# A change to a kernel

A Trainium2 kernel in raw Bass. Each change is traced through the code before it is run; then its result is given, and at the end why.

## The inputs

From the reference program:

~~~python
D_MODEL = 1024
BATCH = 1
SEQ = 512
DEPTH = 1
CTX_LEN = 256
GRID_W = 64
EPS = 1e-6
N_ATTN_HEADS = 8
ATTN_DH = 64
ATTN_DV = 2 * ATTN_DH
ATTN_QK_DIM = N_ATTN_HEADS * 2 * ATTN_DH
ATTN_V_DIM = N_ATTN_HEADS * ATTN_DV
ATTN_SCALE = ATTN_DH ** -0.5
ATTN_QBLOCK = 128
ROPE_THETA = 10000.0
ROPE_AXIS_DIM = ATTN_DH // 2
D_SSD = D_MODEL
SSD_HEADDIM = 64
SSD_HEADS = D_SSD // SSD_HEADDIM
SSD_GROUPS = 4
SSD_HPG = SSD_HEADS // SSD_GROUPS
SSD_STATE = 128
SSD_CONV_W = 3
SSD_CHUNK = 64
XBC_DIM = D_SSD + 2 * SSD_GROUPS * SSD_STATE
IN_SPLITS = (ATTN_QK_DIM, 2 * ATTN_QK_DIM, 2 * ATTN_QK_DIM + ATTN_V_DIM, 2 * ATTN_QK_DIM + ATTN_V_DIM + D_SSD, 2 * ATTN_QK_DIM + ATTN_V_DIM + D_SSD + XBC_DIM, 2 * ATTN_QK_DIM + ATTN_V_DIM + D_SSD + XBC_DIM + 2 * SSD_HEADS)
IN_COLS = IN_SPLITS[-1] + 2 * D_MODEL
N_EXPERTS = 64
EXPERT_FF = 256
SHARED_FF = 256
TOP_K = 8
N_EXPERT_GROUPS = 8
TOPK_GROUPS = 4
ROUTED_SCALE = 2.5
MOE_BLOCK = 128
DEPTH_2 = 2
HEAD_DIM = 64
def setup_inputs(seed=0):
    out = dict(first_inputs(seed))
    for name, value in second_inputs(seed + 1).items():
        if name != "x":
            out[name + "_2"] = value
    return out
def setup_inputs(seed=0):
    import zlib
    import numpy as np
    out = dict(_drawn_inputs(seed))
    spreads = {}
    factors = {'lam_k2': 2.92, 'd_skip': 2.817, 'conv_b_2': 4.95}
    for name, (base, spread) in spreads.items():
        noise = np.random.default_rng([zlib.crc32(name.encode()), seed]).standard_normal(out[name].shape)
        drawn = base * np.exp(spread * noise) if base else spread * noise
        out[name] = jnp.asarray(drawn.astype(out[name].dtype))
    for name, factor in factors.items():
        out[name] = (out[name] * factor).astype(out[name].dtype)
    return out
~~~

## The kernel

This version passes the check below. Parts that the changes do not touch are left out, as marked.

~~~python
import numpy as np
import concourse.bass as bass
from concourse import mybir
from contextlib import ExitStack
F32 = mybir.dt.float32
ACT = mybir.ActivationFunctionType
ALU = mybir.AluOpType
AX = mybir.AxisListType.X
P = 128
D = 1024
KD = D // P
SEQ = 512
NT = SEQ // P
# ... lines 14 to 16 left out
GW = 512
SLOTS = 2
F32R = mybir.dt.float32r
RAW_SLOTS, PART = 4, 2048
class Link:
    def __init__(self, sem):
        self.sem, self.n = sem, 0
# ... lines 24 to 29 left out
        self.buf, self.landed, self.used = buf, landed, used
# ... lines 31 to 40 left out
        self.ps = ctx.enter_context(nc.psum_tensor("banks", [P, 8, GW], F32))
        self.x = self.sb(ctx, "x_tok", [P, NT, D])
        self.hT = self.sb(ctx, "hT", [P, KD, SEQ])
        self.ident = self.sb(ctx, "ident", [P, P])
        self.vlink = Link(self.sem("vector_step"))
# ... lines 46 to 52 left out
        self.split = SplitRing(self)
        self.half = self.sb(ctx, "minus_half", [P, 8])
        self.sems = []
    def sb(self, ctx, name, shape, dt=F32):
        self.uid += 1
        start = (self.nc.sbuf_base + 31) // 32 * 32
        tensor = ctx.enter_context(self.nc.sbuf_tensor(f"{name}_{self.uid}", shape, dt))
        self.placed[id(tensor)] = (tensor, name, start, shape)
        return tensor
    def rounded(self, tensor):
        _, name, start, shape = self.placed[id(tensor)]
        self.uid += 1
        return self.nc.alloc_sbuf_tensor_at(f"{name}_r_{self.uid}", shape, F32R, offset=start)
    def sem(self, name):
        self.uid += 1
        s = self.nc.alloc_semaphore(f"{name}_{self.uid}")
        self.sems.append(s)
        return s
# ... lines 71 to 74 left out
def cols(ap, c0, n=GW):
    return ap[:, c0:c0 + n].rearrange("(k p) n -> p k n", p=P)
# ... lines 77 to 98 left out
    ins = c.nc.tensor.matmul(out, lhs, rhs, start=start, stop=stop)
# ... lines 100 to 107 left out
        self.landed = [c.sem(f"raw_landed{i}") for i in range(RAW_SLOTS)]
# ... lines 109 to 113 left out
    def buffers(self, c, s, spare=()):
        bufs = list(spare) + [c.sb(s, f"weight_part{i}", [P, PART], F32R)[:] for i in range(4 - len(spare))]
        self.parts = [bufs[0:2], bufs[2:4]]
    def ahead(self, sp, tiles):
        self.load(sp, tiles[:RAW_SLOTS])
        self.early = len(tiles[:RAW_SLOTS])
# ... lines 120 to 159 left out
        rounded = c.sem("values_rounded")
        block = s.enter_context(nc.Block())
        @block.scalar
        def _(act):
            for high, _, values in pairs:
                nc.scalar.activation(high, values, ACT.Copy).then_inc(rounded, 1)
        @block.vector
        def _(dve):
            for n, (high, low, values) in enumerate(pairs):
                dve.wait_ge(rounded, n + 1)
                nc.vector.tensor_tensor(low, values, high.bitcast(F32), ALU.subtract)
# ... lines 171 to 173 left out
    ins = c.nc.tensor.matmul(out, lhs[0], rhs[0], start=start, stop=False)
    if c.split.owed:
        c.split.owed = False
# ... lines 177 to 186 left out
        summed = c.sem("nt_summed")
# ... lines 188 to 190 left out
        turned = c.sem("nt_turned")
        taken_v = c.sem("nt_taken_v")
        taken_a = c.sem("nt_taken_a")
        block = s.enter_context(nc.Block())
        if ahead:
            @block.sync
            def _(sp):
                ahead(sp)
# ... lines 199 to 212 left out
        def _(pool):
            pool.wait_ge(meaned, 1)
            nc.gpsimd.tensor_tensor(rs[:], rs[:], c.half[:, 0:nt], ALU.pow).then_inc(rooted, 1)
# ... lines 216 to 252 left out
def plain_transpose(c, src, nt, nk, dst, gain, ahead=None):
    nc = c.nc
    with ExitStack() as s:
        turned = c.sem("pt_turned")
        taken_v = c.sem("pt_taken_v")
        taken_a = c.sem("pt_taken_a")
        block = s.enter_context(nc.Block())
        if ahead:
            @block.sync
            def _(sp):
                c.split.ahead(sp, ahead)
        @block.scalar
        def _(act):
            for t in range(nt):
                act.wait_ge(turned, 2 * t + 2)
                for k in range(4, nk):
                    last = nc.scalar.activation(dst(k, t), turned_block(c, t, k, None), ACT.Copy, scale=gain(k) if gain else 1.0)
                last.then_inc(taken_a, 1)
# ... lines 271 to 292 left out
def residual_tiles(w, K):
    return [[(min(4, K - g), GW, w[g * P:min(g + 4, K) * P, hf * GW:(hf + 1) * GW].rearrange("(k p) n -> p k n", p=P))]
            for g in range(0, K, 4) for hf in range(2)]
def project_residual(c, w, K, lhs, gain_b, pair=None, f=None, spare=()):
# ... lines 297 to 299 left out
    with ExitStack() as s:
# ... lines 301 to 310 left out
        summed = c.sem("pr_summed")
        copied = c.sem("pr_copied")
        meaned = c.sem("pr_meaned")
        rooted = c.sem("pr_rooted")
        block = s.enter_context(nc.Block())
# ... lines 316 to 319 left out
        def _(sp):
            c.split.load(sp, residual_tiles(w, K))
# ... lines 322 to 341 left out
        def _(act):
# ... lines 343 to 353 left out
            for i in range(2 * NT):
# ... lines 355 to 358 left out
                nc.scalar.activation(sq, f[:, t, hf * GW:(hf + 1) * GW], ACT.Square,
                                     accum_out=ss[:, t, hf:hf + 1]).then_inc(summed, 1)
        @block.gpsimd
        def _(pool):
            pool.wait_ge(meaned, 1)
            nc.gpsimd.tensor_tensor(rs[:], rs[:], c.half[:, 0:NT], ALU.pow).then_inc(rooted, 1)
# ... lines 365 to 389 left out
KA = A_W // P
B_HEADS = 16
DH = 64
FF = 2816
KF = FF // P
FT = 256
def attention(c, units):
    nc = c.nc
    U = len(units)
    with ExitStack() as s:
        pr = c.sb(s, "probs", [P, 3, SEQ])
        prT = c.sb(s, "probsT", [P, 2, NT, P])
        nm = c.sb(s, "minus_max", [P, 3])
        scored = c.sem("at_scored")
        maxed = c.sem("at_maxed")
        biased = c.sem("at_biased")
        expd = c.sem("at_exp")
        turned = c.sem("at_turned")
        copied = c.sem("at_copied")
        summed = c.sem("at_summed")
        left = c.sem("at_left")
        block = s.enter_context(nc.Block())
        def scores(i):
            return c.ps[:, (0, 1, 6)[i % 3]]
        @block.tensor
        def _(pe):
            for i in range(U + 3):
                if i < U:
                    u = units[i]
                    W = u["W"]
                    if i >= 3:
                        pe.wait_ge(expd, i - 2)
                    adds = u["adds"]
# ... lines 423 to 447 left out
        def _(act):
            for i in range(U):
# ... lines 450 to 453 left out
                nc.scalar.activation(pr[:, i % 3, 0:u["W"]], scores(i)[:, 0:u["W"]], ACT.Exp, bias=nm[:, i % 3:i % 3 + 1],
                                     scale=DH ** -0.5, accum_out=u["l"]).then_inc(expd, 1)
        @block.vector
        def _(dve):
            for i in range(U + 3):
                if i < U:
# ... lines 460 to 463 left out
                    if i >= 3:
                        dve.wait_ge(expd, i - 2)
                    nc.vector.tensor_scalar(nm[:, i % 3:i % 3 + 1], u["m"], -DH ** -0.5, None, ALU.mult).then_inc(biased, 1)
                if 0 <= i - 2 < U:
                    j = i - 2
                    u = units[j]
                    dve.wait_ge(turned, j + 1)
                    if j >= 2:
                        dve.wait_ge(summed, j - 1)
                    nc.vector.tensor_copy(prT[:, j % 2, 0:u["W"] // P], c.ps[:, 2 + j % 2, 0:u["W"]]).then_inc(copied, 1)
                if 0 <= i - 3 < U:
                    j = i - 3
                    dve.wait_ge(summed, j + 1)
                    nc.vector.tensor_copy(units[j]["out"], c.ps[:, 4 + j % 2, 0:DH]).then_inc(left, 1)
def project_heads(c, jobs, src, ahead=None, given=None, spare=(), scratch=None):
# ... lines 479 to 483 left out
    with ExitStack() as s:
# ... lines 485 to 494 left out
        left = c.sem("ph_left")
# ... lines 496 to 499 left out
        block = s.enter_context(nc.Block())
        @block.sync
        def _(sp):
            c.split.load(sp, [tile for tile, _ in jobs])
            if ahead:
                c.split.ahead(sp, ahead)
        @block.tensor
        def _(pe):
# ... lines 508 to 518 left out
            for _, ws in jobs:
                slot = c.split.take(pe)
                for w in ws:
                    if i >= 4:
                        pe.wait_ge(rawed if works[i - 4][1]["rope"] else left, place[i - 4] + 1)
# ... lines 524 to 537 left out
        def _(act):
            for x in pieces:
                nc.scalar.activation(parts[0][:, 4 * x:4 * x + 4], src[:, 4 * x:4 * x + 4], ACT.Copy).then_inc(src_high, 1)
            c.split.high(c, act)
            r = 0
            for i, (job, w) in enumerate(works):
                if i == first_of[job] and job + 1 < len(jobs):
                    c.split.high(c, act)
                act.wait_ge(done, i + 1)
                n = w["n"]
                bank = c.ps[0:w["m"], i % 4, 0:n]
                if w["rope"]:
                    if r >= 2:
                        act.wait_ge(roped, r - 1)
# ... lines 552 to 558 stand in the diff
                dve.wait_ge(src_high, x + 1)
                nc.vector.tensor_tensor(parts[1][:, 4 * x:4 * x + 4], src[:, 4 * x:4 * x + 4], parts[0][:, 4 * x:4 * x + 4].bitcast(F32), ALU.subtract).then_inc(src_low, 1)
            c.split.low(c, dve)
            r = -1
            for i, (job, w) in enumerate(works):
                if i == first_of[job] and job + 1 < len(jobs):
                    c.split.low(c, dve)
                if not w["rope"]:
# ... lines 567 to 569 left out
                cos, sin, _ = w["rope"]
# ... lines 571 to 579 left out
def ffn_up(c, w_up, conv, bias, gT, parts, ahead):
    nc = c.nc
    with ExitStack() as s:
# ... lines 583 to 593 left out
        block = s.enter_context(nc.Block())
        @block.sync
        def _(sp):
            c.split.load(sp, up_tiles(w_up))
            c.split.ahead(sp, ahead)
# ... lines 599 to 610 left out
        def _(act):
            for x in range(2):
                nc.scalar.activation(parts[0][:, 4 * x:4 * x + 4], c.hT[:, 4 * x:4 * x + 4], ACT.Copy).then_inc(src_high, 1)
            c.split.high(c, act)
            for f in range(KF + 1):
                if f + 1 < KF:
                    c.split.high(c, act)
                if f < KF:
                    for v in range(2):
# ... lines 620 to 623 left out
                        nc.scalar.activation(a[:, f % 2, v], c.ps[:, 2 * (f % 4) + v], ACT.Identity, scale=conv[:, 2, ch:ch + 1],
                                             bias=bias[:, ch:ch + 1]).then_inc(begun, 1)
# ... lines 626 to 630 left out
        def _(dve):
            for x in range(2):
                dve.wait_ge(src_high, x + 1)
                nc.vector.tensor_tensor(parts[1][:, 4 * x:4 * x + 4], c.hT[:, 4 * x:4 * x + 4], parts[0][:, 4 * x:4 * x + 4].bitcast(F32), ALU.subtract).then_inc(src_low, 1)
            c.split.low(c, dve)
            for f in range(KF + 1):
# ... lines 637 to 643 left out
                                                       a[:, f % 2, v, 1:], ALU.mult, ALU.add).then_inc(middle, 1)
                    for v in range(2):
                        ch = v * KF + f
                        dve.wait_ge(middle, 2 * f + v + 1)
                        nc.vector.scalar_tensor_tensor(a[:, f % 2, v, 2:], c.ps[:, 2 * (f % 4) + v, 0:SEQ - 2], conv[:, 0, ch:ch + 1],
                                                       a[:, f % 2, v, 2:], ALU.mult, ALU.add).then_inc(convd, 1)
                if f:
                    u = f - 1
# ... lines 652 to 657 stand in the diff
    with ExitStack() as s2:
        gcol = c.sb(s2, "gain_columns", [P, 5, KD])
        got = c.sem("constants_landed")
        with ExitStack() as s:
            block = s.enter_context(nc.Block())
            @block.sync
            def _(sp):
# ... lines 665 to 676 left out
        def col(i):
            return lambda k: gcol[:, i, k:k + 1]
        def plain(k, tile):
            return c.hT[:, k, tile * P:(tile + 1) * P]
        def ffn(l):
            with ExitStack() as s:
                gT = c.sb(s, "gated", [P, KF, SEQ])
                conv = c.sb(s, "taps", [P, 3, 2 * KF])
                bias = c.sb(s, "conv_bias", [P, 2 * KF])
                landed = c.sem("taps_landed")
                def ahead(sp):
                    for j in range(3):
                        sp.dma_start(conv[:, j], t["conv_w_2"][l, j].rearrange("(k p) -> p k", p=P), allow_slow_non_contiguous=True).then_inc(landed, 16)
                    sp.dma_start(bias[:], t["conv_b_2"][l].rearrange("(k p) -> p k", p=P), allow_slow_non_contiguous=True).then_inc(landed, 16)
                    c.split.ahead(sp, up_tiles(t["w_up_2"][l]))
                    sp.wait_ge(landed, 64)
# ... lines 693 to 696 left out
        with ExitStack() as s:
            o = c.sb(s, "heads_out", [P, NT, A_W])
            with ExitStack() as sa:
                qT = c.sb(sa, "qT", [P, KA, SEQ])
                kT = c.sb(sa, "kT", [P, KA, SEQ])
                v = c.sb(sa, "v", [P, NT, A_W])
                rope = c.sb(sa, "rope", [P, 2, SEQ])
# ... lines 704 to 706 left out
                m = c.sb(sa, "maxima", [P, NT, A_HEADS])
                l = c.sb(sa, "sums", [P, NT, A_HEADS])
                landed = c.sem("masks_landed")
                def ahead(sp):
                    c.split.ahead(sp, [[(KD, FT, cols(t["w_qkv_a_2"][0], n * FT, FT))] for n in range(RAW_SLOTS)])
                    sp.dma_start(rope[:], t["rope2"].rearrange("a p n -> p a n")).then_inc(landed, 16)
# ... lines 713 to 732 left out
                units = []
                for cc in range(4):
                    for h in range(A_HEADS):
                        p0 = DH * (h % 2)
                        g = h // 4
                        keys = slice(0, SEQ) if g == 0 else slice(cc * P, (cc + 1) * P)
                        units.append(dict(
                            W=SEQ if g == 0 else P, q=qT[p0:p0 + DH, h // 2, cc * P:(cc + 1) * P], k=kT[p0:p0 + DH, h // 2, keys],
                            adds=[(c.ident[:], band[:, cc] if g == 0 else diag[:, g - 1], 0)],
# ... lines 742 to 744 left out
                with ExitStack() as b:
                    lse = c.sb(b, "lse", [P, NT, A_HEADS])
                    top = c.sb(b, "top", [P, NT, 4])
                    ready = c.sem("alpha_ready")
                    block = b.enter_context(nc.Block())
                    @block.scalar
                    def _(act):
                        nc.scalar.activation(lse[:], l[:], ACT.Ln).then_inc(ready, 1)
                        act.wait_ge(ready, 2)
                        nc.scalar.activation(lse[:], lse[:], ACT.Exp).then_inc(ready, 1)
                    @block.vector
                    def _(dve):
                        g = lambda i: lse[:, :, 4 * i:4 * i + 4]
                        L = lambda ins: c.vlink(dve, ins)
                        dve.wait_ge(ready, 1)
# ... lines 760 to 764 left out
                        nc.vector.tensor_tensor(g(2), g(2), top[:], ALU.subtract).then_inc(ready, 1)
                        dve.wait_ge(ready, 3)
                        L(nc.vector.tensor_tensor(top[:], g(0), g(1), ALU.add))
                        L(nc.vector.tensor_tensor(top[:], top[:], g(2), ALU.add))
                        L(nc.vector.reciprocal(top[:], top[:]))
                        L(nc.vector.reciprocal(l[:], l[:]))
# ... lines 771 to 773 left out
                        for cc in range(4):
                            oc = o[:, cc].rearrange("p (h d) -> p h d", d=DH)
                            nc.vector.tensor_tensor(oc, oc, lse[:, cc].unsqueeze(2).to_broadcast([P, A_HEADS, DH]), ALU.mult)
            oT = c.sb(s, "oT", [P, KA, SEQ])
            plain_transpose(c, lambda tile: o[:, tile], NT, KA,
                            lambda k, cc: oT[:, k].rearrange("p (u c) -> p u c", c=4)[:, :, cc], None,
                            ahead=residual_tiles(t["w_o_a_2"][0], KA))
# ... lines 781 to 882 stand in the diff
    i = np.arange(P)
    out = {"ident": np.eye(P)}
    le = i[:, None] <= i[None, :]
    out["tri"] = np.stack([le, i[:, None] > i[None, :], i[:, None] >= i[None, :], i[:, None] < i[None, :], le | True])
    out["causal"] = np.where(i[:, None] >= i[None, :], 0.0, NEG)
    tok = np.concatenate([np.arange(SEQ)[r::4] for r in range(4)])
    rel = tok[:, None] - tok[None, :]
# ... lines 890 to 897 stand in the diff
    inv = np.float32(500000.0) ** (-np.arange(0, rd, 2, dtype=np.float32) / np.float32(rd))
    ang = tok.astype(np.float32)[None, :] * inv[:, None]
    cos, sin = np.ones((DH, SEQ), np.float32), np.zeros((DH, SEQ), np.float32)
    cos[:rd] = np.tile(np.cos(ang), (2, 1))
    sin[:rd] = np.tile(np.sin(ang), (2, 1))
    out["rope2"] = np.stack([np.tile(cos, (2, 1)), np.tile(sin, (2, 1))])
    rot = np.zeros((P, P))
    for base in (0, DH):
        for d in range(half):
            rot[base + half + d, base + d] = -1.0
            rot[base + d, base + half + d] = 1.0
    out["rot2"] = rot
    dh1, ax = 64, 32
    inv = np.float32(10000.0) ** (-np.arange(0, ax, 2, dtype=np.float32) / np.float32(ax))
    row = (np.arange(SEQ) // 64).astype(np.float32)
    colm = (np.arange(SEQ) % 64).astype(np.float32)
# ... lines 914 to 917 left out
    for base in (0, 64):
# ... lines 919 to 926 left out
SSD_H, SSD_G, SSD_P = 16, 4, 64
TC = NC + NT
def block1_mixer(c):
    nc, t = c.nc, c.t
    w_in = t["w_in"][0]
    with ExitStack() as s1:
# ... lines 933 to 946 left out
        oT = c.sb(s1, "oT", [P, KD, SEQ])
        diff_attention(c, w_in, h, hc, lam, oT)
        merge(c, w_in, h, yT, oT, [a[:].rearrange("p k n -> p (k n)") for a in hc])
def modulation(c, s1, hT, hcT, lam):
# ... lines 951 to 953 left out
    with ExitStack() as s:
# ... lines 955 to 966 left out
        landed = c.sem("ada_landed")
# ... lines 968 to 970 left out
        left = c.sem("ada_left")
        turned = c.sem("ada_turned")
        lamd = c.sem("lambda_steps")
        LOADS = 2 + 4 + 2 + 2 + 4 + 1
        with ExitStack() as b:
            block = b.enter_context(nc.Block())
            @block.sync
            def _(sp):
                def load(dst, src, slow=False, sem=landed):
                    sp.dma_start(dst, src, allow_slow_non_contiguous=slow).then_inc(sem, 16)
# ... lines 981 to 998 left out
            def _(act):
                act.wait_ge(cond_landed, 32)
                nc.scalar.activation(cc[:], cc[:], ACT.Silu).then_inc(silud, 1)
                act.wait_ge(lamd, 2)
                nc.scalar.activation(le[:], le[:], ACT.Exp).then_inc(lamd, 1)
# ... lines 1004 to 1054 left out
def ssd(c, s0, w_in, h, hc, xt, yT):
# ... lines 1056 to 1059 left out
    cT = c.sb(s0, "C_T", [P, SSD_G, SEQ])
    dt = c.sb(s0, "dt", [P, TC, 2 * SSD_H])
    da = c.sb(s0, "dt_a", [P, TC, 2 * SSD_H])
    tri = c.sb(s0, "triangles", [P, 5, P])
    LE, GT, GE, LT, ONES = range(5)
# ... lines 1065 to 1068 left out
    with ExitStack() as s:
        btok = c.sb(s, "B_tokens", [P, TC, SSD_G * P])
        with ExitStack() as b:
            taps = c.sb(b, "taps", [P, 3, 16])
            bias = c.sb(b, "conv_bias", [P, 16])
# ... lines 1074 to 1103 left out
                def _(sp):
                    c.split.load(sp, dt_tiles(w_in))
# ... lines 1106 to 1206 left out
        expd = c.sem("so_exp")
        mixed = c.sem("so_mixed")
        diag = c.sem("so_diagonal")
        ready = c.sem("so_ready")
        block = s.enter_context(nc.Block())
        units = [(tile, g) for tile in range(NT) for g in range(SSD_G)]
        U = len(units)
# ... lines 1214 to 1256 left out
        def _(act):
            for i in range(U):
                b = 4 * (i % 2)
                act.wait_ge(done, i + 1)
                if i >= 2:
                    act.wait_ge(diag, i - 1)
                nc.scalar.activation(mt[:, i % 2].rearrange("p d h n -> p (d h n)"), c.ps[:, b + 1:b + 3].rearrange("p b n -> p (b n)"), ACT.Exp).then_inc(expd, 1)
# ... lines 1264 to 1300 left out
def conv_project(c, w_in, h, hc, xt, bT, cT, btok, taps, bias, spare, scratch):
    nc = c.nc
    N = 16
    ALL = CTX + SEQ
# ... lines 1305 to 1313 left out
        turned = c.sem("cp_turned")
        taken_v = c.sem("cp_taken_v")
        taken_a = c.sem("cp_taken_a")
        block = s.enter_context(nc.Block())
# ... lines 1318 to 1322 left out
        def _(sp):
            c.split.load(sp, conv_tiles(w_in))
            c.split.ahead(sp, dt_tiles(w_in))
# ... lines 1326 to 1346 left out
        def tokens(j, a, z):
            return xt[:, a:z, j * P:(j + 1) * P] if j < 8 else btok[:, a:z, (j - 8) * P:(j - 7) * P]
# ... lines 1349 to 1394 left out
    U = SSD_G * NT
# ... lines 1396 to 1410 left out
            def _(sp):
                sp.dma_start(gcol[:], t["g_ssd_norm"][0].rearrange("(k p) -> p k", p=P), allow_slow_non_contiguous=True).then_inc(landed, 16)
                c.split.load(sp, [[(KD, GP, cols(w_in, Z0 + g * GP, GP))] for g in range(SSD_G)])
                sp.wait_ge(landed, 16)
# ... lines 1415 to 1444 left out
            def _(pool):
                pool.wait_ge(meaned, 1)
                nc.gpsimd.tensor_tensor(ss[:], ss[:], c.half[:, 0:4].unsqueeze(1).to_broadcast([P, NT, SSD_G]), ALU.pow).then_inc(meaned, 1)
# ... lines 1448 to 1466 left out
def diff_attention(c, w_in, h, hc, lam, oT):
    nc, t = c.nc, c.t
    ALL = CTX + SEQ
    with ExitStack() as s:
        o = c.sb(s, "heads_out", [P, NT, D])
# ... lines 1472 to 1474 left out
            rope = c.sb(sa, "rope", [P, 2, SEQ])
# ... lines 1476 to 1480 left out
                def _(sp):
                    sp.dma_start(rope[:], t["rope1"].rearrange("a p n -> p a n")).then_inc(landed, 16)
                    sp.dma_start(rot[:], t["rot1"]).then_inc(landed, 16)
                    sp.dma_start(gcol[:], t["g_attn_subln"].rearrange("a p -> p a"), allow_slow_non_contiguous=True).then_inc(landed, 16)
                    sp.wait_ge(landed, 48)
                @block.vector
                def _(dve):
                    dve.wait_ge(landed, 48)
                    nc.vector.tensor_scalar(gcol[:], gcol[:], 1.0 - LAM_INIT, None, ALU.mult)
            for hh in range(2):
                with ExitStack() as sh:
                    qT = c.sb(sh, "qT", [P, 4, SEQ])
                    kT = c.sb(sh, "kT", [P, 4, ALL])
# ... lines 1494 to 1522 left out
            def _(pool):
                pool.wait_ge(step, 1)
                nc.gpsimd.tensor_tensor(ss[:], ss[:], c.half[:].unsqueeze(1).to_broadcast([P, NT, 8]), ALU.pow).then_inc(step, 1)
            @block.vector
            def _(dve):
                nc.vector.tensor_scalar(ss[:], ss[:], 1.0 / P, EPS, ALU.mult, ALU.add).then_inc(step, 1)
                dve.wait_ge(step, 2)
                for tile in range(NT):
                    ot = o[:, tile].rearrange("p (h q) -> p h q", q=P)
                    nc.vector.tensor_tensor(ot, ot, ss[:, tile].unsqueeze(2).to_broadcast([P, 8, P]), ALU.mult)
        plain_transpose(c, lambda tile: o[:, tile], NT, KD, lambda k, tile: oT[:, k, tile * P:(tile + 1) * P], lambda k: gcol[:],
                        ahead=merge_tiles(c))
def diff_units(c, hh, qT, kT, v, o, ss, lam, scratch):
    nc = c.nc
    ALL = CTX + SEQ
    SC = 64 ** -0.5
    units = [(tile, h) for tile in range(NT) for h in range(4)]
    U = len(units)
    with ExitStack() as s:
        pr = c.sb(s, "probs", [P, 3, 2, ALL])
        prT = scratch[:, 0:3].rearrange("p a n -> p (a n)").rearrange("p (i t n) -> p i t n", i=2, t=TC)
        sq = scratch[:, 3, 0:P]
        mx = c.sb(s, "maxima", [P, 2, 2])
        ls = c.sb(s, "sums", [P, 3, 2])
        scored = c.sem("du_scored")
        first = c.sem("du_first_component")
        biased = c.sem("du_biased")
        expd = c.sem("du_exp")
        mixed = c.sem("du_mixed")
        turned = c.sem("du_turned")
        copied_a = c.sem("du_copied_a")
        copied_v = c.sem("du_copied_v")
        summed = c.sem("du_summed")
        left = c.sem("du_left")
        squared = c.sem("du_squared")
        block = s.enter_context(nc.Block())
        def scores(i):
            return c.ps[:, 3 * (i % 2):3 * (i % 2) + 3].rearrange("p b n -> p (b n)")
# ... lines 1561 to 1668 left out
            def _(sp):
                c.split.load(sp, merge_tiles(c))
                c.split.ahead(sp, residual_tiles(t["w_out"][0], KD))
# ... lines 1672 to 1711 left out
EXPERTS, TOP_K, GROUPS, TOP_GROUPS, EF = 64, 8, 8, 4, 256
# ... lines 1713 to 1716 left out
PICKED = -3e30
# ... lines 1718 to 1732 left out
def route(c, h_dram, table, erow, count):
    nc, t = c.nc, c.t
    LE, LT, ONES = range(3)
    E = EXPERTS
    with ExitStack() as s:
        ht = c.sb(s, "h_tokens", [P, NT, D])
        tri = c.sb(s, "triangles", [P, 3, P])
        bias = c.sb(s, "router_bias", [P, E])
# ... lines 1741 to 1744 left out
        sg = c.sb(s, "scores", [P, NT, E])
# ... lines 1746 to 1759 left out
        pick = c.sb(s, "picks", [P, TOP_K, E])
# ... lines 1761 to 1764 left out
        landed = c.sem("ro_landed")
        inited = c.sem("ro_table_started")
        logits = c.sem("ro_logits")
        scored = c.sem("ro_scores")
# ... lines 1769 to 1771 left out
        summed = c.sem("ro_summed")
# ... lines 1773 to 1776 left out
        turned = c.sem("ro_turned")
        copied = c.sem("ro_copied")
        stored = c.sem("ro_stored")
        block = s.enter_context(nc.Block())
# ... lines 1781 to 1824 left out
        def _(act):
            act.wait_ge(logits, 1)
            nc.scalar.activation(sg[:].rearrange("p t e -> p (t e)"), c.ps[:, 0, 0:NT * E], ACT.Sigmoid).then_inc(scored, 1)
            for tile in range(NT):
                act.wait_ge(turned, tile + 1)
                for b in range(2):
                    nc.scalar.activation(ht[:, tile, b * GW:(b + 1) * GW], c.ps[:, 6 + b], ACT.Copy).then_inc(copied, 1)
        @block.gpsimd
        def _(pool):
            pool.wait_ge(filled, 1)
            pool.wait_ge(inited, 16)
            for tile in range(NT):
                for r in range(TOP_K):
                    nc.gpsimd.indirect_dma_start(table, bass.IndirectOffsetOnAxis(desti[:, tile, r:r + 1], 0), pay[:, tile, r], None).then_inc(sent, 16)
            pool.wait_ge(sent, 16 * NT * TOP_K)
        @block.vector
        def _(dve):
            L = lambda ins: c.vlink(dve, ins)
            V = nc.vector
# ... lines 1844 to 1926 left out
        block = s.enter_context(nc.Block())
        @block.sync
        def _(sp):
            load_weights(c, sp, [[(0, KD, EF, cols(t["w_sh_gate"][0], 0, EF)), (KD * EF, KD, EF, cols(t["w_sh_up"][0], 0, EF))],
                                 whole(cols(t["w_sh_down"][0], 0, D))])
# ... lines 1932 to 1947 left out
        def _(act):
            for f in range(2):
                act.wait_ge(up, f + 1)
                nc.scalar.activation(sl[:, f], c.ps[:, 2 * f], ACT.Silu).then_inc(silud, 1)
        @block.vector
        def _(dve):
            for f in range(2):
                dve.wait_ge(silud, f + 1)
                nc.vector.tensor_tensor(hid[:, f], sl[:, f], c.ps[:, 2 * f + 1], ALU.mult).then_inc(gated, 1)
            for tile in range(NT):
                dve.wait_ge(down, tile + 1)
                nc.vector.tensor_copy(acc[:, tile], c.ps[:, 2 * tile:2 * tile + 2].rearrange("p b n -> p (b n)"))
# ... lines 1960 to 1978 left out
        up_done, silud, gated, turned, copied, down_done = sems("up_done"), sems("silued"), sems("gated"), sems("hid_turned"), sems("hid_copied"), sems("down_done")
        x_turned, x_low, x_high, y_ready = sems("x_turned"), sems("x_low"), sems("x_high"), sems("y_ready")
        passed = c.sem("waits_passed")
        cleared = c.sem("gathered_cleared")
        block = s.enter_context(nc.Block())
# ... lines 1984 to 2153 left out
        landed = [c.sem(f"rows_landed{p}") for p in range(2)]
        reduced = c.sem("co_reduced")
        added = c.sem("co_added")
        summed = c.sem("co_summed")
        meaned = c.sem("co_meaned")
        block = s.enter_context(nc.Block())
        src = y_dram.rearrange("(t p r) d -> t p r d", p=P, r=TOP_K)
        @block.sync
        def _(sp):
            for tile in range(NT):
                if tile >= 2:
                    sp.wait_ge(reduced, tile - 1)
                sp.dma_start(rows[:, tile % 2], src[tile]).then_inc(landed[tile % 2], 16)
        @block.scalar
        def _(act):
            for tile in range(NT):
                act.wait_ge(added, tile + 1)
                if tile:
                    act.wait_ge(summed, tile)
                nc.scalar.activation(sq[:], acc[:, tile], ACT.Square, accum_out=ss[:, tile:tile + 1]).then_inc(summed, 1)
        @block.gpsimd
        def _(pool):
            pool.wait_ge(meaned, 1)
            nc.gpsimd.tensor_tensor(ss[:], ss[:], c.half[:, 0:NT], ALU.pow).then_inc(meaned, 1)
# ... lines 2178 to 2208 left out
        landed = c.sem("x_landed")
# ... lines 2210 to 2214 left out
            def _(sp):
                sp.dma_start(c.x[:], t["x"][0].rearrange("(t p) d -> p t d", p=P)).then_inc(landed, 16)
                sp.dma_start(c.ident[:], t["ident"]).then_inc(landed, 16)
                sp.wait_ge(landed, 32)
            @block.vector
            def _(dve):
                nc.vector.memset(c.half[:], -0.5)
# ... lines 2222 to 2229 left out
            def _(sp):
                sp.dma_start(out[0].rearrange("(t p) d -> p t d", p=P), c.x[:]).then_inc(stored, 16)
                sp.wait_ge(stored, 16)
# ... lines 2233 to 2240 left out
    t = {k.split("_", 1)[1]: nc.dram_tensor(k, v.shape, mybir.dt.from_np(v.dtype), kind="ExternalInput").ap() for k, v in arrays.items()}
# ... lines 2242 to 2245 left out
~~~

## The check

Each version is built for the chip and then run in the instruction-level simulator with its race detector on. The run must end, and the outputs must be finite and agree with the reference within bounds. A version can fail by a data race, a semaphore race, a deadlock, NaN or inf, wrong values, a read of memory that it has not written, or a refusal by the build. The simulator fills memory that was never written with NaN and refuses most reads of bytes that still belong to an earlier tile. The race detector takes semaphore waits and drains, with what follows from them, as order. Queue order serves between TensorE's matmuls and transposes, except in the row-tile case below; on another engine it does not order a compute instruction's write after an earlier compute instruction's read, whatever the distance. It also counts as data races, when nothing orders them, two engines on one PSUM bank and 32-partition quadrant, reads included; two matmuls from different row tiles of one tiling mode into one bank and quadrant; and two Pool instructions in which different Q7 cores both read or both write the same 16 partitions, the cores being counted from each operand's start partition. A wait on an engine's compute instruction covers its earlier compute instructions. Most reads of SBUF or PSUM bytes last written under another tensor's name are refused, padding included.

## Change 1, to the kernel above

~~~diff
--- before.py
+++ after.py
@@ -552,7 +552,9 @@
                     nc.scalar.activation(raw[:, r % 2, 0:n], bank, ACT.Copy).then_inc(rawed, 1)
                     r += 1
                 else:
-                    nc.scalar.activation(w["out"], bank, ACT.Copy).then_inc(left, 1)
+                    if w.get("shape"):
+                        bank = w["shape"](bank)
+                    nc.scalar.activation(w["out"], bank, ACT.Copy, scale=w.get("scale", 1.0)).then_inc(left, 1)
         @block.vector
         def _(dve):
             for x in pieces:
@@ -652,6 +654,187 @@
                     dve.wait_ge(gelud, u + 1)
                     dve.wait_ge(convd, 2 * u + 2)
                     nc.vector.tensor_tensor(gT[:, u], g[:, u % 2], a[:, u % 2, 1], ALU.mult).then_inc(multd, 1)
+def fox(c, t, lf, qT, kT, vp, oT):
+    nc = c.nc
+    U = B_HEADS * NT
+    PB = 5
+    with ExitStack() as s:
+        cT = c.sb(s, "cumulated_parts", [P, SEQ], F32R)
+        chigh = c.sb(s, "cumulated_high", [3 * B_HEADS, SEQ], F32R)
+        pick = c.sb(s, "minus_head", [P, B_HEADS, P])
+        tri = c.sb(s, "triangles", [P, 3, P])
+        bf = c.sb(s, "forget_bias", [P, B_HEADS])
+        qp = c.sb(s, "q_parts", [P, 2, 2, 2, SEQ], F32R)
+        kp = c.sb(s, "k_parts", [P, 2, 2, SEQ], F32R)
+        pr = c.sb(s, "probs", [P, PB, SEQ])
+        nm = c.sb(s, "minus_max", [P, 4])
+        l = c.sb(s, "sums", [P, PB])
+        pT = c.hT
+        pick_r, tri_r, ident_r = c.rounded(pick), c.rounded(tri), c.rounded(c.ident)
+        landed = c.sem("fox_landed")
+        prepared = c.sem("fox_prepared")
+        def prepare(pool, f):
+            p = f % 2
+            first, second = slice(0, DH), slice(DH, P)
+            if f:
+                pool.wait_ge(prepared, 6 * f)
+            nc.gpsimd.tensor_copy(kp[:, p, 0], kT[:, f]).then_inc(prepared, 1)
+            nc.gpsimd.tensor_copy(qp[first, p, 0, 0], qT[first, f]).then_inc(prepared, 1)
+            pool.wait_ge(prepared, 6 * f + 2)
+            nc.gpsimd.tensor_copy(qp[second, p, 1, 0], qT[second, f]).then_inc(prepared, 1)
+            pool.wait_ge(prepared, 6 * f + 3)
+            nc.gpsimd.tensor_tensor(kp[:, p, 1], kT[:, f], kp[:, p, 0].bitcast(F32), ALU.subtract).then_inc(prepared, 1)
+            nc.gpsimd.tensor_tensor(qp[first, p, 0, 1], qT[first, f], qp[first, p, 0, 0].bitcast(F32), ALU.subtract).then_inc(prepared, 1)
+            pool.wait_ge(prepared, 6 * f + 5)
+            nc.gpsimd.tensor_tensor(qp[second, p, 1, 1], qT[second, f], qp[second, p, 1, 0].bitcast(F32), ALU.subtract).then_inc(prepared, 1)
+        with ExitStack() as b:
+            z = c.sb(b, "z", [P, NT, B_HEADS])
+            e = c.sb(b, "e", [P, NT, B_HEADS])
+            ready = c.sem("forget_ready")
+            summed = c.sem("forget_summed")
+            parted = c.sem("forget_parted")
+            cleared = c.sem("fox_cleared")
+            block = b.enter_context(nc.Block())
+            @block.sync
+            def _(sp):
+                sp.dma_start(tri[:, 0], t["tri"][0]).then_inc(landed, 16)
+                sp.dma_start(tri[:, 1], t["tri"][4]).then_inc(landed, 16)
+                sp.dma_start(tri[:, 2], t["causal"]).then_inc(landed, 16)
+                sp.dma_start(bf[:], t["b_f_2"].unsqueeze(0).to_broadcast([P, B_HEADS])).then_inc(landed, 16)
+                sp.dma_start(pick[:], t["pick"]).then_inc(landed, 16)
+                sp.wait_ge(landed, 80)
+            @block.gpsimd
+            def _(pool):
+                nc.gpsimd.memset(qp[:].bitcast(F32), 0.0).then_inc(cleared, 1)
+                pool.wait_ge(cleared, 1)
+                nc.gpsimd.memset(vp[:, :, :, DH:DH + P], 0.0)
+                prepare(pool, 0)
+                prepare(pool, 1)
+            @block.scalar
+            def _(act):
+                act.wait_ge(ready, 1)
+                nc.scalar.activation(e[:], e[:], ACT.Exp, scale=-1.0).then_inc(ready, 1)
+                act.wait_ge(ready, 2)
+                nc.scalar.activation(e[:], e[:], ACT.Ln, bias=1.0).then_inc(ready, 1)
+                act.wait_ge(summed, 1)
+                nc.scalar.activation(chigh[:], c.ps[0:3 * B_HEADS, 0], ACT.Copy).then_inc(parted, 1)
+            @block.vector
+            def _(dve):
+                L = lambda ins: c.vlink(dve, ins)
+                nc.vector.memset(cT[:].bitcast(F32), 0.0)
+                nc.vector.memset(lf[:, :, B_HEADS:2 * B_HEADS], 0.0)
+                dve.wait_ge(landed, 80)
+                L(nc.vector.tensor_tensor(z[:], lf[:, :, 0:B_HEADS], bf[:].unsqueeze(1).to_broadcast([P, NT, B_HEADS]), ALU.add))
+                nc.vector.scalar_tensor_tensor(e[:], z[:], -1.0, z[:], ALU.mult, ALU.max).then_inc(ready, 1)
+                dve.wait_ge(ready, 3)
+                for i in (0, 2):
+                    nc.vector.scalar_tensor_tensor(lf[:, :, i * B_HEADS:(i + 1) * B_HEADS], z[:], 0.0, e[:], ALU.min, ALU.subtract).then_inc(ready, 1)
+                dve.wait_ge(parted, 1)
+                nc.vector.tensor_copy(cT[0:B_HEADS], chigh[0:B_HEADS].bitcast(F32))
+                r = slice(2 * B_HEADS, 3 * B_HEADS)
+                nc.vector.tensor_tensor(cT[r], c.ps[r, 0], chigh[r].bitcast(F32), ALU.subtract)
+            @block.tensor
+            def _(pe):
+                pe.wait_ge(ready, 5)
+                for i in range(NT):
+                    for j in range(i + 1):
+                        last = nc.tensor.matmul(c.ps[0:3 * B_HEADS, 0, i * P:(i + 1) * P], lf[:, j], tri[:, 0 if j == i else 1],
+                                                start=j == 0, stop=j == i)
+                last.then_inc(summed, 1)
+        scored = c.sem("fox_scored")
+        maxed = c.sem("fox_maxed")
+        expd = c.sem("fox_exp")
+        normed = c.sem("fox_normed")
+        turned = c.sem("fox_turned")
+        copied = c.sem("fox_copied")
+        headed = c.sem("fox_heads")
+        left = c.sem("fox_left")
+        block = s.enter_context(nc.Block())
+        def scores(n):
+            return c.ps[:, n % 4, 0:(n % NT + 1) * P]
+        @block.sync
+        def _(sp):
+            c.split.ahead(sp, residual_tiles(t["w_o_b_2"][0], KD))
+        @block.gpsimd
+        def _(pool):
+            for f in range(2, KD):
+                pool.wait_ge(scored, 8 * (f - 1))
+                prepare(pool, f)
+        @block.tensor
+        def _(pe):
+            for n in range(U + 4):
+                if n < U:
+                    h, i = divmod(n, NT)
+                    f, half = divmod(h, 2)
+                    W = (i + 1) * P
+                    if n % 8 == 0:
+                        pe.wait_ge(prepared, 6 * (f + 1))
+                    if n >= 4:
+                        pe.wait_ge(expd, n - 3)
+                    q = [qp[:, f % 2, half, x, i * P:W] for x in range(2)]
+                    k = [kp[:, f % 2, x, 0:W] for x in range(2)]
+                    nc.tensor.matmul(scores(n), q[0], k[0], start=True, stop=False)
+                    nc.tensor.matmul(scores(n), q[0], k[1], start=False, stop=False)
+                    nc.tensor.matmul(scores(n), q[1], k[0], start=False, stop=False)
+                    nc.tensor.matmul(scores(n), pick_r[:, h], cT[:, 0:W], start=False, stop=False)
+                    nc.tensor.matmul(c.ps[:, n % 4, i * P:W], ident_r[:], tri_r[:, 2], start=False, stop=True).then_inc(scored, 1)
+                if 0 <= n - 3 < U:
+                    j = n - 3
+                    pe.wait_ge(normed, j + 1)
+                    if j >= 2:
+                        pe.wait_ge(copied, j - 1)
+                    for b in range(j % NT + 1):
+                        last = nc.tensor.transpose(c.ps[:, 4 + j % 2, b * P:(b + 1) * P], pr[:, j % PB, b * P:(b + 1) * P], c.ident[:])
+                    last.then_inc(turned, 1)
+                j = n - 4
+                if j >= 0 and j % NT == NT - 1:
+                    h = j // NT
+                    f, half = divmod(h, 2)
+                    pe.wait_ge(copied, j + 1)
+                    if half == 0 and f >= 2:
+                        pe.wait_ge(left, f - 1)
+                    for b in range(NT):
+                        last = nc.tensor.matmul(c.ps[:, 6 + f % 2, b * P:SEQ], vp[:, b, f, half * P:(half + 1) * P], pT[:, NT * half + b, b * P:SEQ],
+                                                start=half == 0 and b == 0, stop=half == 1 and b == NT - 1)
+                    last.then_inc(headed, 1)
+        @block.scalar
+        def _(act):
+            for n in range(U + 3):
+                if n < U:
+                    W = (n % NT + 1) * P
+                    act.wait_ge(maxed, n + 1)
+                    if n >= PB:
+                        act.wait_ge(turned, n - PB + 1)
+                    nc.scalar.activation(pr[:, n % PB, 0:W], scores(n), ACT.Exp, bias=nm[:, n % 4:n % 4 + 1],
+                                         accum_out=l[:, n % PB:n % PB + 1]).then_inc(expd, 1)
+                if 0 <= n - 3 < U:
+                    j = n - 3
+                    h, i = divmod(j, NT)
+                    act.wait_ge(turned, j + 1)
+                    if i == 0 and h >= 2:
+                        act.wait_ge(headed, h - 1)
+                    nc.scalar.activation(pT[:, NT * (h % 2):NT * (h % 2) + i + 1, i * P:(i + 1) * P],
+                                         c.ps[:, 4 + j % 2, 0:(i + 1) * P].rearrange("p (b n) -> p b n", n=P), ACT.Copy).then_inc(copied, 1)
+        @block.vector
+        def _(dve):
+            for n in range(U + 6):
+                if n < U:
+                    dve.wait_ge(scored, n + 1)
+                    if n >= 4:
+                        dve.wait_ge(expd, n - 3)
+                    nc.vector.tensor_reduce(nm[:, n % 4:n % 4 + 1], scores(n), AX, ALU.max, negate=True).then_inc(maxed, 1)
+                if 0 <= n - 1 < U:
+                    j = n - 1
+                    r = l[:, j % PB:j % PB + 1]
+                    row = pr[:, j % PB, 0:(j % NT + 1) * P]
+                    dve.wait_ge(expd, j + 1)
+                    c.vlink(dve, nc.vector.reciprocal(r, r))
+                    nc.vector.tensor_scalar(row, row, r, None, ALU.mult).then_inc(normed, 1)
+                j = n - 5
+                if j >= 0 and j % 8 == 7:
+                    f = j // 8
+                    dve.wait_ge(headed, 2 * f + 2)
+                    nc.vector.tensor_copy(oT[:, f], c.ps[:, 6 + f % 2]).then_inc(left, 1)
 def block2(c):
     nc, t = c.nc, c.t
     gains = t["norm_gains_2"]
@@ -781,102 +964,41 @@
             project_residual(c, t["w_o_a_2"][0], KA, oT, c.gate[:, 0])
         ffn(0)
         with ExitStack() as s:
-            o = c.sb(s, "heads_out", [P, NT, D])
+            oT = c.sb(s, "oT", [P, KD, SEQ])
             with ExitStack() as sa:
-                hk = o[:].rearrange("p t d -> p (t d)").rearrange("p (k n) -> p k n", n=SEQ)
                 def ahead(sp):
                     c.split.ahead(sp, [[(KD, FT, cols(t["w_q_b_2"][0], n * FT, FT))] for n in range(D // FT)])
                     gain_rows(sp, 1)
                 norm_transpose(c, c.x, NT, [(plain, col(2), None),
-                                            (lambda k, tile: hk[:, k, tile * P:(tile + 1) * P], col(4), None)],
+                                            (lambda k, tile: oT[:, k, tile * P:(tile + 1) * P], col(4), None)],
                                ahead=ahead)
                 qT = c.sb(sa, "qT", [P, KD, SEQ])
                 kT = c.sb(sa, "kT", [P, KD, SEQ])
-                v = c.sb(sa, "v", [P, NT, D])
-                lf = c.sb(sa, "log_forget", [P, NT, B_HEADS])
-                landed = c.sem("fox_landed")
-                def features(w, c0, dst):
+                lf = c.sb(sa, "log_forget", [P, NT, 3 * B_HEADS])
+                def features(w, c0, dst, scale):
                     return [([(KD, FT, cols(w, c0 + n * FT, FT))],
-                             [dict(m=P, n=SEQ, out=dst[:, 2 * n + f], rope=None,
+                             [dict(m=P, n=SEQ, out=dst[:, 2 * n + f], rope=None, scale=scale,
                                    lhs=lambda w, h, k, f=f: w[:, k * FT + f * P:k * FT + (f + 1) * P],
                                    rhs=lambda w, h, k: h[:, k]) for f in range(2)]) for n in range(D // FT)]
-                def tokens(w, c0, width, out):
+                def tokens(w, c0, width, out, shape):
                     return ([(KD, width, cols(w, c0, width))],
-                            [dict(m=P, n=width, out=out(tile), rope=None,
+                            [dict(m=P, n=width, out=out(tile), rope=None, shape=shape,
                                   lhs=lambda w, h, k, tile=tile: h[:, k, tile * P:(tile + 1) * P],
                                   rhs=lambda w, h, k: w[:, k * width:(k + 1) * width]) for tile in range(NT)])
                 kvf = t["w_kvf_2"]
-                kvf_jobs = (features(kvf, 0, kT) +
-                                    [tokens(kvf, D + n * FT, FT, lambda tile, n=n: v[:, tile, n * FT:(n + 1) * FT]) for n in range(D // FT)] +
-                                    [tokens(kvf, 2 * D, B_HEADS, lambda tile: lf[:, tile])])
-                project_heads(c, features(t["w_q_b_2"][0], 0, qT), c.hT, ahead=[tile for tile, _ in kvf_jobs])
-                project_heads(c, kvf_jobs, hk)
-                cT = c.sb(sa, "cumulated", [B_HEADS, SEQ])
-                m = c.sb(sa, "maxima", [P, NT, B_HEADS])
-                l = c.sb(sa, "sums", [P, NT, B_HEADS])
-                tri = c.sb(sa, "triangles", [P, 3, P])
-                pick = c.sb(sa, "minus_head", [B_HEADS, B_HEADS, P])
-                bf = c.sb(sa, "forget_bias", [P, B_HEADS])
-                with ExitStack() as b:
-                    z = c.sb(b, "z", [P, NT, B_HEADS])
-                    e = c.sb(b, "e", [P, NT, B_HEADS])
-                    ready = c.sem("forget_ready")
-                    summed = c.sem("forget_summed")
-                    block = b.enter_context(nc.Block())
-                    @block.sync
-                    def _(sp):
-                        sp.dma_start(tri[:, 0], t["tri"][0]).then_inc(landed, 16)
-                        sp.dma_start(tri[:, 1], t["tri"][4]).then_inc(landed, 16)
-                        sp.dma_start(tri[:, 2], t["causal"]).then_inc(landed, 16)
-                        sp.dma_start(pick[:], t["pick"]).then_inc(landed, 16)
-                        sp.dma_start(bf[:], t["b_f_2"].unsqueeze(0).to_broadcast([P, B_HEADS])).then_inc(landed, 16)
-                        sp.wait_ge(landed, 80)
-                    @block.scalar
-                    def _(act):
-                        act.wait_ge(ready, 1)
-                        nc.scalar.activation(e[:], e[:], ACT.Exp, scale=-1.0).then_inc(ready, 1)
-                        act.wait_ge(ready, 2)
-                        nc.scalar.activation(e[:], e[:], ACT.Ln, bias=1.0).then_inc(ready, 1)
-                    @block.vector
-                    def _(dve):
-                        L = lambda ins: c.vlink(dve, ins)
-                        dve.wait_ge(landed, 80)
-                        L(nc.vector.tensor_tensor(z[:], lf[:], bf[:].unsqueeze(1).to_broadcast([P, NT, B_HEADS]), ALU.add))
-                        nc.vector.scalar_tensor_tensor(e[:], z[:], -1.0, z[:], ALU.mult, ALU.max).then_inc(ready, 1)
-                        dve.wait_ge(ready, 3)
-                        nc.vector.scalar_tensor_tensor(lf[:], z[:], 0.0, e[:], ALU.min, ALU.subtract).then_inc(ready, 1)
-                        dve.wait_ge(summed, 1)
-                        nc.vector.tensor_copy(cT[:], c.ps[0:B_HEADS, 0])
-                    @block.tensor
-                    def _(pe):
-                        pe.wait_ge(ready, 4)
-                        for i in range(NT):
-                            for j in range(i + 1):
-                                last = nc.tensor.matmul(c.ps[0:B_HEADS, 0, i * P:(i + 1) * P], lf[:, j], tri[:, 0 if j == i else 1],
-                                                        start=j == 0, stop=j == i)
-                        last.then_inc(summed, 1)
-                units = []
-                for i in range(NT):
-                    for h in range(B_HEADS):
-                        p0 = DH * (h % 2)
-                        W = (i + 1) * P
-                        units.append(dict(
-                            W=W, q=qT[p0:p0 + DH, h // 2, i * P:(i + 1) * P], k=kT[p0:p0 + DH, h // 2, 0:W],
-                            adds=[(pick[:, h], cT[:, 0:W], 0), (c.ident[:], tri[:, 2], i * P)],
-                            v=[v[:, b, h * DH:(h + 1) * DH] for b in range(i + 1)],
-                            out=o[:, i, h * DH:(h + 1) * DH], m=m[:, i, h:h + 1], l=l[:, i, h:h + 1]))
-                attention(c, units)
-                with ExitStack() as b:
-                    block = b.enter_context(nc.Block())
-                    @block.vector
-                    def _(dve):
-                        c.vlink(dve, nc.vector.reciprocal(l[:], l[:]))
-                        for i in range(NT):
-                            oi = o[:, i].rearrange("p (h d) -> p h d", d=DH)
-                            nc.vector.tensor_tensor(oi, oi, l[:, i].unsqueeze(2).to_broadcast([P, B_HEADS, DH]), ALU.mult)
-            oT = c.sb(s, "oT", [P, KD, SEQ])
-            plain_transpose(c, lambda tile: o[:, tile], NT, KD, lambda k, tile: oT[:, k, tile * P:(tile + 1) * P], None,
-                            ahead=residual_tiles(t["w_o_b_2"][0], KD))
+                q_jobs = features(t["w_q_b_2"][0], 0, qT, DH ** -0.5)
+                k_jobs = features(kvf, 0, kT, 1.0)
+                v_tiles = [[(KD, FT, cols(kvf, D + n * FT, FT))] for n in range(D // FT)] + [[(KD, B_HEADS, cols(kvf, 2 * D, B_HEADS))]]
+                project_heads(c, q_jobs, c.hT, ahead=[tile for tile, _ in k_jobs] + v_tiles)
+                vp = c.sb(sa, "v_padded", [P, NT, KD, 2 * P])
+                in_pairs = lambda bank: bank.rearrange("p (f s d) -> p f s d", s=2, d=DH)
+                v_jobs = [tokens(kvf, D + n * FT, FT,
+                                 lambda tile, n=n: vp[:, tile, 2 * n:2 * n + 2].rearrange("p f (s d) -> p f s d", s=4)[:, :, 0::3],
+                                 in_pairs) for n in range(D // FT)]
+                f_job = tokens(kvf, 2 * D, B_HEADS, lambda tile: lf[:, tile, 0:B_HEADS], None)
+                idle_hT = c.rounded(c.hT)[:].rearrange("p k n -> p (k n)").rearrange("p (i n) -> p i n", n=PART)
+                project_heads(c, k_jobs + v_jobs + [f_job], oT, spare=[idle_hT[:, i] for i in range(2)])
+                fox(c, t, lf, qT, kT, vp, oT)
             project_residual(c, t["w_o_b_2"][0], KD, oT, c.gate[:, 0])
         ffn(1)
 def constants():
@@ -890,8 +1012,9 @@
     out["band"] = np.where((rel >= 0) & (rel <= 128), 0.0, NEG).reshape(NT, P, SEQ)
     causal = i[:, None] >= i[None, :]
     out["diag"] = np.stack([np.where(causal, 0.0, NEG), np.where(causal & (i[:, None] % 4 == i[None, :] % 4), 0.0, NEG)])
-    pick = np.zeros((B_HEADS, B_HEADS, P))
-    pick[np.arange(B_HEADS), np.arange(B_HEADS)] = -(DH ** 0.5)
+    pick = np.zeros((P, B_HEADS, P))
+    for base in (0, 2 * B_HEADS):
+        pick[base + np.arange(B_HEADS), np.arange(B_HEADS)] = -1.0
     out["pick"] = pick
     rd = DH // 4
     half = rd // 2
~~~

### Trace

1. Hunks in order.
- `project_heads` act branch: optional `shape` on the bank view and optional `scale`.
- New `fox`: tensors cT, chigh, pick, tri, bf, qp, kp, pr, nm, l; aliases `pick_r, tri_r, ident_r`; `pT = c.hT`; banks 0-3 scores, 4-5 transposes, 6-7 heads; 14 semaphores.
- `block2`: `oT` replaces `o`/`hk`; `vp` is [P, 4, 8, 256]; `lf` has 48 columns; `idle_hT` is given as `spare`; `attention`, the final scaling and `plain_transpose` leave.
- `constants`: `pick` becomes [128, 16, 128], -1 on rows 0-15 and 32-47.

2. Does the reshaped copy fit? The bank is [128, 256], viewed as f=2, s=2, d=64. The output `vp[:, tile, 2 * n:2 * n + 2]` splits its 256 columns into s=4 and takes `0::3`, so s=0 and 3, columns 0:64 and 192:256. Both sides are [128, 2, 2, 64]. Pool zeroes `DH:DH + P`, columns 64:192. Half 0 reads [v, 0] and half 1 reads [0, v], all written under `vp`. The layout closes.

3. Weight ring. `v_tiles` repeats the tiles of `v_jobs` and `f_job` in order. `idle_hT` gives 4096/2048 = 2 parts. The first projection reads c.hT as its source, the second reads oT, so the alias is idle. Here the ring writes those bytes itself before reading them. The ring's bodies are left out.

4. Forget block. `ready` goes 1 (DVE), 2 and 3 (ACT), 4 and 5 (DVE, i = 0 and 2). PE waits 5. `lf` columns 16:32 were zeroed earlier on DVE, which that wait covers. PSUM rows 0:48 of bank 0 are written by PE and copied by ACT after `summed`; rows 32:48 are read by DVE after `parted`. The `cT` memset precedes the copy to `cT[0:B_HEADS]`; the chain DVE ready 5, PE, ACT, `parted` orders the two. Rows 32:48 start on a quadrant. Values: row group 0 holds the high part, group 32 the low part, matching `for base in (0, 2 * B_HEADS)`.

5. Pool cores in `prepare`, f=0. The kp copy uses core k on partitions 16k; the first-half q copy has cores 0-3 on 0-63. The second-half copy has cores 0-3 on 64-127, against cores 4-7 earlier; `pool.wait_ge(prepared, 6 * f + 2)` separates them and covers the vp memset too. Next, wait 3 precedes the kp subtraction, which again uses cores 4-7 on 64-127; wait 5 precedes the last subtraction. For f=1 the wait is 6. The qp memset is awaited through `cleared`. No pair stays open.

6. qp/kp slot reuse. f=2 waits `scored` 8, all scores of f=0. f=7 waits 48, scores 0-47, so f=5 is done. PE at n=16 waits `prepared` 18; at n=56 it waits 48. The zero halves of qp are never overwritten.

7. Score banks. n=4 uses bank 0 and waits `expd` 1; n=63 uses bank 3 and waits 60, so exp of 59 is done. DVE reads the bank before `maxed`, ACT after it. Slot nm n%4 is guarded by `expd` n-3. Slots pr and l n%5: ACT at n=5 waits `turned` 1, which follows `normed` 1.

8. Transposes and heads. j=2 waits `copied` 1 before bank 4. Head h=2 rewrites pT rows 0-3 after `headed` 1. pT block b is read at columns b*P:512 and ACT writes exactly i >= b. Bank 6 at f=2 waits `left` 1; the last copy, f=7, falls at DVE n=68 < 70 and waits `headed` 16. The first matmul, b=0 of half 0, covers all 512 columns with start, so the group clears once.

9. Can the loops block? PE at step n needs `normed` n-2, produced by DVE step n-2, whose first wait is `scored` n-1, already issued. Heads need `copied` n-3, ACT step n-1, requiring `maxed` n, hence score n-1, issued a step earlier. `headed` for f is needed by DVE at 8f+12, while PE issues it at 8f+11. There is no cycle.

10. Arithmetic. q carries 1/8, so `pick` at -1 and exp without scale agree. The three products high·high, high·low, low·high keep precision. Normalizing before the transpose replaces the final scaling.

11. Space. Fox adds 2048+2048+8192+1536+64+16384+8192+10240+16+20, with z and e 512 more: about 48 KiB, beside vp 32, qT and kT 32, oT 16, x and hT 32 KiB. Several persistent allocations are left out, so no total can be formed. Semaphores: 14 new against 14 gone.

12. Who writes the bytes of the three aliases? `rounded` does `self.nc.alloc_sbuf_tensor_at(f"{name}_r_{self.uid}", shape, F32R, offset=start)`, a separate tensor with its own name over the same bytes. The writers of the bytes that the score matmuls read through them are `sp.dma_start(pick[:], t["pick"])`, `sp.dma_start(tri[:, 2], t["causal"])` and, at kernel start, `sp.dma_start(c.ident[:], t["ident"])`. All use the F32 names. No line writes through `pick_r`, `tri_r` or `ident_r`.

13. Are they read under the new name? Yes: `nc.tensor.matmul(scores(n), pick_r[:, h], cT[:, 0:W], ...)` and `ident_r[:], tri_r[:, 2]`, both first at n=0. The last write of those bytes carries another tensor's name, which the check refuses on a read. By contrast cT, qp, kp and chigh use `bitcast` on the same tensor and stay under one name, and idle_hT is written through its alias first. Later reads of c.hT as pT follow ACT writes to c.hT. Only these three aliases cross names on a read.

14. Weighing. Waits, banks, slots and Pool core order close. The crossing at n=0 is met on every schedule: `pick_r` is first, then `ident_r` and `tri_r`. The residual doubt is whether the ownership test follows explicitly placed aliases and whether the builder objects sooner to F32R operands made by F32 writers. The forecast is a refused read of bytes belonging to another tensor.

Verdict before the run: it reads memory that it has not written, or goes out of bounds (chance of passing: 36 in 100).

### Result

The version read memory that it had not written, or went out of bounds.

~~~text
RuntimeError: Attempt to read data for sbuf tensor minus_head_r_534_15876 (id: 261) accessed memory that's potentially conflicting with
  - minus_head_526 (line 59, 
~~~

## Trying a fix

Steps 12 and 13 found this fault: minus_head_r_534 is `pick_r`, refused at the first scores over minus_head_526, the F32 name that the DMA wrote. A repair must write each alias before PE reads it, leaving `c.ident` to the F32 transposes.

~~~diff
--- before.py
+++ after.py
@@ -671,5 +671,5 @@
         l = c.sb(s, "sums", [P, PB])
         pT = c.hT
-        pick_r, tri_r, ident_r = c.rounded(pick), c.rounded(tri), c.rounded(c.ident)
+        pick_r, tri_r = c.rounded(pick), c.rounded(tri)
         landed = c.sem("fox_landed")
         prepared = c.sem("fox_prepared")
@@ -731,4 +731,7 @@
                     nc.vector.scalar_tensor_tensor(lf[:, :, i * B_HEADS:(i + 1) * B_HEADS], z[:], 0.0, e[:], ALU.min, ALU.subtract).then_inc(ready, 1)
                 dve.wait_ge(parted, 1)
+                nc.vector.tensor_copy(pick_r[:], pick[:])
+                nc.vector.tensor_copy(tri_r[:, 2], tri[:, 2])
+                nc.vector.tensor_copy(tri_r[:, 0], c.ident[:])
                 nc.vector.tensor_copy(cT[0:B_HEADS], chigh[0:B_HEADS].bitcast(F32))
                 r = slice(2 * B_HEADS, 3 * B_HEADS)
@@ -778,5 +781,5 @@
                     nc.tensor.matmul(scores(n), q[1], k[0], start=False, stop=False)
                     nc.tensor.matmul(scores(n), pick_r[:, h], cT[:, 0:W], start=False, stop=False)
-                    nc.tensor.matmul(c.ps[:, n % 4, i * P:W], ident_r[:], tri_r[:, 2], start=False, stop=True).then_inc(scored, 1)
+                    nc.tensor.matmul(c.ps[:, n % 4, i * P:W], tri_r[:, 0], tri_r[:, 2], start=False, stop=True).then_inc(scored, 1)
                 if 0 <= n - 3 < U:
                     j = n - 3
~~~

DVE now writes every byte that the scores read through `pick_r` and `tri_r`, after `landed` 80. The identity takes slot 0 of `tri`, whose last F32 read precedes `summed`, hence `parted`. No space or semaphore is added, and 1, -1 and 0 stay exact. The risks are a check that dislikes a copy onto its own bytes under two names, the left-out space total, and a fault hidden so far. A pass is more likely than not. Chance of passing: 80 in 100.

The patched version passed the check.

The pass confirms three copies and no further fault behind them; it was not run on a chip. They give the bytes a write under the name read. "A repair must write each alias" is too strong: the patch itself drops `ident_r` and puts the identity in slot 0 of `tri_r`. The forecast's exact values leave out `NEG`. The `pick` and mask copies need only `landed` 80; behind `parted` they also wait for PE's forget matmuls, which they do not need.

## Why change 1 failed

The rule comes from the check: most reads of bytes last written under another tensor's name are refused. Before the change the score matmuls read `pick[:, h]`, `c.ident[:]` and `tri[:, 2]` under the names that the DMAs had written, which protected them.

A chip has no tensor names. The DMAs had landed before that block ended (`sp.wait_ge(landed, 80)`), and the identity at kernel start, so the aliases would have read the intended bytes. The objection is the checker's alone, as far as the code shows. The patch therefore only quiets the check: apart from any rounding of `NEG`, the score matmuls get the values that the aliases already held.

The trace in hindsight. Steps 12 and 13 decided it. Recounted and agreeing: `prepared` 18 at n=16 and 48 at n=56, the last head copy at n=68 of 70, 14 semaphores against 14, and about 48 KiB for `fox`.

The first result settles the doubt in step 14: the ownership test does follow explicitly placed aliases, and no earlier refusal of F32R operands came. The patched version keeps the waits, banks and slots of steps 4 to 9, so the check found no fault in them.

Step 3 and the `idle_hT` remark in step 13 rested on left-out ring code, and step 11 left the space total open. The patch adds no tensor and the version passes, so the allocations fit and the ring's use of the alias held in the check.

To carry over. When a change adds a second tensor placed over an existing one to read it at another dtype, check at each read that the bytes' last write went under the name being read; a DMA into the original name does not count for a read through the alias in this checker. A `bitcast` of the written tensor, as `cT`, `qp` and `kp` use, stays under one name.
